# A change to a kernel

A Trainium2 kernel in Tile. Each change is traced through the code before it is run; then its result is given, and at the end why.

## The inputs

From the reference program:

~~~python
D_MODEL = 1024
BATCH = 1
SEQ = 2048
DEPTH = 2
GRID_W = 64
CTX_LEN = 256
HEAD_DIM = 64
BLOCK_Q = 128
ROPE_THETA = 10000.0
EPS = 1e-6
NEG_INF = -1e30
A_HEADS = 8
A_KV_HEADS = 2
B_HEADS = 8
NA_ROWS = 8
NA_COLS = 16
C_HEADS = 4
D_HEADS = 8
D_KV_HEADS = 2
D_WINDOW = 128
MIX_EVEN = (A_HEADS + B_HEADS) * HEAD_DIM
MIX_ODD = C_HEADS * 2 * HEAD_DIM + D_HEADS * HEAD_DIM
EVEN_SPLITS = (A_HEADS * HEAD_DIM, A_KV_HEADS * HEAD_DIM, A_KV_HEADS * HEAD_DIM,
               B_HEADS * HEAD_DIM, B_HEADS * HEAD_DIM, B_HEADS * HEAD_DIM, MIX_EVEN)
ODD_SPLITS = (C_HEADS * 2 * HEAD_DIM, C_HEADS * 2 * HEAD_DIM, C_HEADS * 2 * HEAD_DIM,
              D_HEADS * HEAD_DIM, D_KV_HEADS * HEAD_DIM, D_KV_HEADS * HEAD_DIM, MIX_ODD)
IN_EVEN = sum(EVEN_SPLITS)
IN_ODD = sum(ODD_SPLITS)
N_EVEN = (DEPTH + 1) // 2
N_ODD = DEPTH // 2
SCALE = HEAD_DIM ** -0.5
kernel_name = 'hybrid_prefix_dit_block'
_drawn_inputs = setup_inputs
def setup_inputs(seed: int = 0) -> dict:
    key = jax.random.key(seed)
    ks = jax.random.split(key, 17)
    f32 = jnp.float32
    def nrm(k, shape, s):
        return jax.random.normal(k, shape, f32) * s
    return {
        'x': nrm(ks[0], (BATCH, SEQ, D_MODEL), 1.0),
        'c': nrm(ks[1], (BATCH, D_MODEL), 1.0),
        'ctx': nrm(ks[2], (BATCH, CTX_LEN, D_MODEL), 1.0),
        'c_ctx': nrm(ks[3], (D_MODEL,), 1.0),
        'w_mod': nrm(ks[4], (DEPTH, D_MODEL, 3 * D_MODEL), 0.5 * D_MODEL ** -0.5),
        'b_mod': nrm(ks[5], (DEPTH, 3 * D_MODEL), 0.02),
        'w_in_even': nrm(ks[6], (N_EVEN, D_MODEL, IN_EVEN), D_MODEL ** -0.5),
        'w_out_even': nrm(ks[7], (N_EVEN, MIX_EVEN, D_MODEL), MIX_EVEN ** -0.5),
        'a_q_norm': 1.0 + nrm(ks[8], (N_EVEN, HEAD_DIM), 0.02),
        'a_k_norm': 1.0 + nrm(ks[9], (N_EVEN, HEAD_DIM), 0.02),
        'b_rpb': nrm(ks[10], (N_EVEN, B_HEADS, 2 * NA_ROWS - 1, 2 * NA_COLS - 1), 0.1),
        'w_in_odd': nrm(ks[11], (N_ODD, D_MODEL, IN_ODD), D_MODEL ** -0.5),
        'w_out_odd': nrm(ks[12], (N_ODD, MIX_ODD, D_MODEL), MIX_ODD ** -0.5),
        'c_lambda': nrm(ks[13], (N_ODD, 4, HEAD_DIM), 0.1),
        'c_subln': 1.0 + nrm(ks[14], (N_ODD, 2 * HEAD_DIM), 0.02),
        'd_sinks': nrm(ks[15], (N_ODD, D_HEADS), 0.5),
        'final_norm': 1.0 + nrm(ks[16], (D_MODEL,), 0.02),
    }
def setup_inputs(seed=0):
    import zlib
    import numpy as np
    out = dict(_drawn_inputs(seed))
    spreads = {}
    factors = {'ctx': 3.459,
     'b_mod': 4.96,
     'a_q_norm': 8.0,
     'a_k_norm': 8.0,
     'b_rpb': 42.059,
     'c_lambda': 8.0,
     'c_subln': 37.469,
     'd_sinks': 64.0,
     'final_norm': 8.107}
    for name, (base, spread) in spreads.items():
        noise = np.random.default_rng([zlib.crc32(name.encode()), seed]).standard_normal(out[name].shape)
        drawn = base * np.exp(spread * noise) if base else spread * noise
        out[name] = jnp.asarray(drawn.astype(out[name].dtype))
    for name, factor in factors.items():
        out[name] = (out[name] * factor).astype(out[name].dtype)
    return out
~~~

## The kernel

This version passes the check below. Parts that the changes do not touch are left out, as marked.

~~~python
import math
from contextlib import ExitStack
import concourse.bass as bass
import concourse.tile as tile
from concourse import mybir
from concourse.masks import make_identity
F32 = mybir.dt.float32
F16 = mybir.dt.float16
AF = mybir.ActivationFunctionType
ALU = mybir.AluOpType
AX = mybir.AxisListType
PSUM = bass.MemoryType.PSUM
DRAM = bass.MemoryType.DRAM
P = 128
DM = 1024
NLAT = 2048
NCTX = 256
NTOK = NLAT + NCTX
NT = NTOK // P
NPAIR = NT // 2
HD = 64
NIN = 3328
EPS = 1e-6
NEG = -1e30
# ... lines 25 to 37 stand in the diff
    lead = 1
    zact = True
    pinw = True
    hbufs = 4
    earlyA = 1000
    mp0 = 9
    mrate = 3
    xat = 3
# ... lines 46 to 52 stand in the diff
    pbufs = 3
    evac_act = True
    lvec = (4,)
    def __init__(self, ctx, nc, tc, I, out):
        self.ctx, self.nc, self.tc, self.I, self.out = ctx, nc, tc, I, out
        self.flip = 0
        self.consts()
    def pool(self, stack, name, bufs=1, space=None, side="left"):
        kw = {} if space is None else {"space": space}
        if space is None:
            kw["side"] = side
        if space != DRAM:
            kw["reuse_waits"] = "tile"
        return stack.enter_context(self.tc.tile_pool(name=name, bufs=bufs, **kw))
    def mm(self, out, l, r, s=True, e=True, skip=False):
        return self.nc.tensor.matmul(out=out, lhsT=l, rhs=r, start=s, stop=e, skip_group_check=skip)
    def consts(self):
        nc, I = self.nc, self.I
        cp = self.cp = self.pool(self.ctx, "const")
        dp = self.dp = self.pool(self.ctx, "scratch", space=DRAM)
        self.idf = cp.tile([P, P], F32, name="idf")
        make_identity(nc, self.idf)
        self.idh = cp.tile([P, P], F16, name="idh")
# ... lines 76 to 84 left out
        self.lnp = cp.tile([P, 1], F32, name="lnp")
# ... lines 86 to 91 left out
        self.rope_c = cp.tile([P, 16, HD], F32, name="rope_c")
        self.rope_s = cp.tile([P, 16, HD], F32, name="rope_s")
        self.qk = [dp.tile([26 if l else 26, P, NTOK], F16, name=f"qk{l}") for l in range(2)]
        self.v64 = [dp.tile([10 if l == 0 else 2, P, NT, 129], F16, name=f"v64_{l}") for l in range(2)]
# ... lines 96 to 99 left out
    def small(self, name, w=1):
        return self.smp.tile([P, w], F32, name=name, tag=f"s{w}_{name}")
# ... lines 102 to 104 left out
        nc, I = self.nc, self.I
# ... lines 106 to 112 left out
        ps = self.ptr.tile([P, 512], F32, name="ptr")
# ... lines 114 to 118 left out
        ps2 = self.ptr.tile([P, 512], F32, name="ptr")
# ... lines 120 to 122 left out
    def mod_cols(self, l, j, wp, on_pe):
# ... lines 124 to 144 left out
        ps = pool[0].tile([P, 512], F32, name=pool[1])
        for i, (l_, r_) in enumerate(terms):
            self.mm(ps[0:2, 0:256], l_, r_, i == 0, i == len(terms) - 1)
        m2 = wp.tile([2, 256], F32, name="m2", bufs=2)
        nc.vector.tensor_copy(out=m2, in_=ps[0:2, 0:256])
        pool = (self.ptr, "ptr") if l == 0 and j < 8 else (self.pO, "pO")
        ps2 = pool[0].tile([P, 512], F32, name=pool[1])
        for g in range(2):
            nc.tensor.transpose(out=ps2[:, 2 * g:2 * g + 2], in_=m2[:, g * P:(g + 1) * P], identity=self.idf[:2, :2])
        bias = self.bT[:, 24 * l + 2 * j:24 * l + 2 * j + 2].unsqueeze(2).broadcast_to([P, 2, 2])
        nc.vector.tensor_tensor(out=self.mod[l][:, 2 * j:2 * j + 2, :], in0=ps2[:, 0:4].rearrange("p (g a) -> p g a", a=2),
                                in1=bias, op=ALU.add)
    def mod_scales(self, l):
        nc = self.nc
        sc1 = self.small("sc1", 16)
        nc.vector.tensor_scalar(out=sc1.rearrange("p (a k) -> p k a", a=2), in0=self.mod[l][:, 8:16, :],
                                scalar1=1.0, scalar2=None, op0=ALU.add)
        sq = self.small("sq32", 32)
# ... lines 163 to 166 left out
        s = self.small("sqs")
        nc.vector.tensor_reduce(out=s, in_=sq, op=ALU.add, axis=AX.X)
        rs = self.small("hrs")
        self.norm_from_sum(s, self.hn[l], rs)
        nc.vector.tensor_scalar(out=self.sc[l].rearrange("p a k -> p (a k)"), in0=sc1, scalar1=rs, scalar2=T15,
                                op0=ALU.mult, op1=ALU.mult)
        self.shlast = nc.vector.tensor_scalar(out=self.sh[l].rearrange("p a k -> p k a"), in0=shv, scalar1=rs, scalar2=T15,
# ... lines 174 to 180 stand in the diff
        self.powm(rnorm, n2, 1)
        nc.vector.tensor_tensor(out=norm, in0=n2, in1=rnorm, op=ALU.mult)
    def rows(self, src, p, t):
        return src[(2 * p + t) * P:(2 * p + t + 1) * P, :]
    def src_rows(self, l, p, t):
        if l:
            return self.x1[p][t * P:(t + 1) * P, :]
        if p < NPAIR - 1:
            return self.I["x"][0, (2 * p + t) * P:(2 * p + t + 1) * P, :]
        return self.I["ctx"][0, t * P:(t + 1) * P, :]
# ... lines 191 to 194 left out
    def hT_load(self, l, p):
# ... lines 196 to 200 left out
        for t in range(2):
            xt = xp.tile([P, DM], F32, name=f"xt{t}" if first else "xt", bufs=1 if first else 4)
            self.xload[p] = nc.sync.dma_start(out=xt, in_=self.src_rows(l, p, t))
            for i in range(n):
                junk = xp.tile([P, DM // n], F16, name="xjunk", bufs=1)
                nc.scalar.activation(out=junk, in_=xt[:, i * DM // n:(i + 1) * DM // n], func=AF.Square,
                                     accum_out=ss[:, n * t + i:n * t + i + 1])
            xn.append(xt)
        if first:
            s2 = self.small("ss", 2)
            nc.vector.tensor_reduce(out=s2, in_=ss.rearrange("p (t i) -> p t i", i=2), op=ALU.add, axis=AX.X)
            ss = s2
        r = self.small("xr", 2)
        nc.vector.tensor_scalar(out=r, in0=ss, scalar1=1.0 / DM, scalar2=EPS, op0=ALU.mult, op1=ALU.add)
        rs = self.small("xrs", 2)
        self.powm(rs, r, 2)
        for t in range(2):
            nc.vector.tensor_scalar(out=xn[t], in0=xn[t], scalar1=rs[:, t:t + 1], scalar2=None, op0=ALU.mult)
        return xn
    def hT_make(self, l, p, xn, hp):
        nc = self.nc
# ... lines 222 to 230 stand in the diff
                    nc.tensor.transpose(out=ps[:, j * 256 + t * P:j * 256 + (t + 1) * P],
                                        in_=xn[t][:, k * P:(k + 1) * P], identity=self.idf)
            tf = self.xp.tile([P, 2, 256], F32, name="hf32", bufs=self.hbufs)
            for j in range(2):
                k = 2 * kk + j
                pv = ps[:, j * 256:(j + 1) * 256]
                scale, shift = self.sc[l][:, a, k:k + 1], self.sh[l][:, a, k:k + 1]
                if kk % 2:
                    nc.scalar.activation(out=tf[:, j], in_=pv, func=AF.Identity, scale=scale, bias=shift)
                else:
                    nc.vector.tensor_scalar(out=tf[:, j], in0=pv, scalar1=scale, scalar2=shift, op0=ALU.mult, op1=ALU.add)
            if kk % 2:
                nc.vector.tensor_copy(out=hT[:, 2 * kk:2 * kk + 2, 0], in_=tf)
            else:
                nc.scalar.copy(out=hT[:, 2 * kk:2 * kk + 2, 0], in_=tf)
            nc.gpsimd.tensor_tensor(out=hT[:, 2 * kk:2 * kk + 2, 1], in0=tf, in1=hT[:, 2 * kk:2 * kk + 2, 0],
                                    op=ALU.subtract)
        return hT
    def split_w(self, key, src, ncol, wp, tag):
# ... lines 250 to 252 left out
        tiles = [wp.tile([P, 2, ncol], F16, name=f"{tag}", tag=tag) for _ in range(8)]
# ... lines 254 to 259 left out
        rs = self.small("wrs")
# ... lines 261 to 269 left out
    def project(self, hT, W, pin):
        ps = self.pmm.tile([P, 512], F32, name="pmm")
        for t in range(2):
            o = ps[:, t * 256:(t + 1) * 256]
            sl = slice(t * P, (t + 1) * P)
# ... lines 275 to 290 left out
        ps = self.ptr.tile([P, 512], F32, name="ptr").bitcast(F16)
# ... lines 292 to 320 left out
        src = ps[:, :].rearrange("p (t x) -> p t x", t=2)[:, :, :nh * HD].rearrange("p t (h d) -> p t h d", d=HD)
# ... lines 322 to 334 left out
        src = ps[:, :].rearrange("p (t x) -> p t x", t=2)[:, :, :nh * HD].rearrange("p t (h d) -> p t h d", d=HD)
# ... lines 336 to 339 left out
        ms = self.small("msq", 8)
        nc.vector.tensor_scalar(out=ms[:, :2 * nh], in0=ssq[:, :2 * nh], scalar1=1.0 / HD, scalar2=self.epsA(key),
                                op0=ALU.mult, op1=ALU.add)
        rs = self.small("rsq", 8)
# ... lines 344 to 353 left out
        nc.scalar.copy(out=HL[:, :, :nh, 0], in_=xr)
# ... lines 355 to 369 left out
    def post_v(self, dst, p, ps, c0, nh, d, h0):
# ... lines 371 to 374 left out
        src = ps[:, :].rearrange("p (t x) -> p t x", t=2)[:, :, c0:c0 + nh * d].rearrange("p t (h d) -> p h t d", d=d)
# ... lines 376 to 380 left out
    def post_z(self, l, p, ps, c0, zs, gs):
        nc = self.nc
        th = self.tp.tile([P, 512], F32, name="zth", tag="rp1")
        nc.scalar.activation(out=th, in_=ps, func=AF.Tanh, scale=zs)
        zz = self.tp.tile([P, 512], F32, name="zz", tag="rp2")
        if self.zact:
            nc.scalar.activation(out=zz, in_=ps, func=AF.Copy, scale=gs)
        else:
            nc.vector.tensor_scalar(out=zz, in0=ps, scalar1=gs, scalar2=None, op0=ALU.mult)
        nc.vector.scalar_tensor_tensor(out=zz, in0=th, scalar=1.0, in1=zz, op0=ALU.add, op1=ALU.mult)
        nc.sync.dma_start(out=self.G[l][p * 256:(p + 1) * 256, c0:c0 + 256].rearrange("(t q) x -> q t x", t=2),
                          in_=zz.rearrange("q (t x) -> q t x", t=2))
    def col(self, name, w=1):
        return self.cp.tile([P, w], F32, name=name)
    def hf(self, l, key, c, name, extra=None):
        nc = self.nc
        t = self.col(name)
        nc.vector.tensor_scalar(out=t, in0=self.F[key], scalar1=self.hn[l], scalar2=c, op0=ALU.mult, op1=ALU.mult)
# ... lines 399 to 453 stand in the diff
        else:
# ... lines 455 to 541 stand in the diff
        nc = self.nc
# ... lines 543 to 612 stand in the diff
        Q2 = self.qp.tile([65, 256], F16, name="Q2")
        nc.sync.dma_start(out=Qt, in_=self.qk[l][unit, :, qb * 256:(qb + 1) * 256])
        nc.sync.dma_start(out=Q2[0:64], in_=self.qk[l][unit, 0:64, qb * 256:(qb + 1) * 256])
        self.Qcur = (Qt, Q2)
        yield
        Zs = []
        for t in range(2):
            mx = self.smf.tile([P, 5], F32, name="mx")
            for j in range(5):
                c, n = j * 512, min(512, NTOK - j * 512)
                ps = self.pM.tile([P, 512], F32, name="pM")
                self.mm(ps[:, :n], Qt[:, t * P:(t + 1) * P], KH[:, c:c + n])
                nc.vector.tensor_reduce(out=mx[:, j:j + 1], in_=ps[:, :n], op=ALU.max, axis=AX.X)
                yield
            m = self.smf.tile([P, 1], F32, name="m")
            nc.vector.tensor_reduce(out=m, in_=mx, op=ALU.max, axis=AX.X)
            Z = self.Z[self.zi % 4]
# ... lines 630 to 633 left out
        pz = self.pM.tile([P, 512], F32, name="pM")
# ... lines 635 to 637 left out
    def r_scores(self, g, Q, KH, KL, esc):
        nc = self.nc
        Qt, Q2 = Q
# ... lines 641 to 643 left out
        S = self.pSs[1].tile([P, 1024], F32, name="pS")
# ... lines 645 to 648 left out
        Pm = self.wp.tile([P, 1024], F32, name="Pm", bufs=self.pbufs)
        nc.scalar.activation(out=Pm[:, :n], in_=S[:, :n], func=AF.Exp, scale=esc[0], bias=self.lnp)
        H = self.wp.tile([P, 1024], F16, name="H", bufs=self.lag + 2)
        L = self.wp.tile([P, 1024], F16, name="L", bufs=self.lag + 2)
        nc.scalar.copy(out=H[:, :n], in_=Pm[:, :n])
# ... lines 654 to 656 left out
    def r_values(self, kts, H, L, Ov, V, d):
        for j, kt in enumerate(kts):
            for t in range(2):
                sl = slice(j * 256 + t * P, j * 256 + (t + 1) * P)
# ... lines 661 to 681 left out
                o = self.pO.tile([P, 512], F32, name="pO")
# ... lines 683 to 719 left out
    def out_pair(self, l, p, y2, W, gate, ks=range(8), src=None, xos=None, dst=None, base=0, maxima=None):
        nc = self.nc
        ks = list(ks)
        c0, c1 = (ks[0] - base) * P, (ks[-1] + 1 - base) * P
# ... lines 724 to 781 left out
        rs = self.small("frs")
# ... lines 783 to 789 left out
    def layer_front(self, l, stack):
        nc, I = self.nc, self.I
# ... lines 792 to 804 left out
        xns, W = {}, None
# ... lines 806 to 827 left out
        for ci, (name, c0) in enumerate(chunks):
# ... lines 829 to 842 left out
            for p in range(npair):
# ... lines 844 to 877 left out
                elif name == "kvd":
                    self.post_qk(1, p, ps, 2, 24, True)
                    self.post_v(self.v64[1], p, ps, 128, 2, 64, 0)
# ... lines 881 to 886 left out
                else:
                    self.post_z(l, p, ps, zi * 256, aux["zs"], aux["gs"])
            self.run_deferred()
            W = Wn
            if ci == (2 if l == 0 else 0):
                mods.drain()
                if l == 0:
                    self.mod_scales(1)
                xs.close()
# ... lines 896 to 902 stand in the diff
                self.hps[p] = self.pool(s, f"hT{l}_{p}", side="right")
            self.smp = self.pool(s, f"sm{l}", 4)
            vp = self.pool(s, f"vst{l}")
            self.tp = self.pool(s, f"t{l}", 2)
        else:
            for p in range(NPAIR - 1, 0, -1):
                self.hps[p] = self.pool(s, f"hT{l}_{p}")
            vp = self.pool(s, f"vst{l}")
            self.yp = self.pool(s, f"ya{l}", 2)
# ... lines 912 to 920 left out
        for w, nh in ((129, 4),) if l == 0 else ((129, 2), (257, 2)):
            self.vst[w] = [vp.tile([P, nh, 2, w], F16, name=f"vst{w}_{i}") for i in range(2 + l)]
            for v in self.vst[w]:
                self.nc.gpsimd.memset(v[:, :, :, w - 1:w], 1.0)
    def attn_pools(self, l, s):
# ... lines 926 to 940 stand in the diff
            if st == "q":
                if start in done:
                    acc += rate
                    while acc >= 1.0:
                        if next(attn, False) is not True:
# ... lines 946 to 948 left out
            else:
                done.add(st)
        for _ in attn:
            pass
    def dense_kv(self, l, unit, vsrc, h, pool, w, tag):
        nc = self.nc
        KH = pool.tile([P, NTOK], F16, name=f"KH{tag}")
        KL = pool.tile([65, NTOK], F16, name=f"KL{tag}")
# ... lines 957 to 962 left out
        V = pool.tile([P, NT, w], F16, name=f"V{tag}")
        nc.sync.dma_start(out=V, in_=vsrc[h])
        return KH, KL, V
    def layer0(self):
        nc, I = self.nc, self.I
        with ExitStack() as s:
# ... lines 969 to 987 left out
            def blocks():
                for half in range(2):
# ... lines 990 to 992 left out
                    for h in range(4 * half, 4 * half + 4):
# ... lines 994 to 999 left out
                        for n, blk in enumerate(self.b_head(h, e, e8)):
                            yield blk
                            if n % 2 == 0:
                                b = next(cx, None)
                                if b is not None:
                                    yield b
                                    if b[0] is None:
                                        b = next(cx, None)
                                        if b is not None:
                                            yield b
                for b in cx:
                    yield b
            def attn():
# ... lines 1013 to 1025 stand in the diff
            self.interleave(self.layer_front(0, s), attn(), done, "vb0", self.rate0)
        if self.upto == 1:
            return
        with ExitStack() as s:
            wo, kv = self.back_pools("A", s)
            K = {}
            def kvs(g):
                if g not in K:
                    K[g] = self.dense_kv(0, 8 + g, self.v64[0], g, kv[0], 129, g)
                return K[g]
            filler = Filler()
            gates = [None, None]
            def prep():
                with ExitStack() as s2:
                    self.wst = self.pool(s2, "wstA", 2)
                    yield from self.out_weights(0, wo)
# ... lines 1042 to 1058 left out
            def back(u):
                qb, h = u
                if h == 0:
                    ya = [self.yp.tile([P, DM], F32, name=f"ya{t}") for t in range(2)]
# ... lines 1063 to 1121 left out
        rs = self.small("wrs")
# ... lines 1123 to 1131 left out
        self.W = [wo.tile([P, 2, DM], F16, name=f"wo{k}") for k in range(8)]
# ... lines 1133 to 1153 left out
    def back_pools(self, tag, s):
# ... lines 1155 to 1159 left out
        self.pO = self.pool(s, f"pO{tag}", 1, PSUM)
# ... lines 1161 to 1164 left out
        self.yp = self.pool(s, f"y{tag}", 2)
# ... lines 1166 to 1169 left out
        if tag == "C":
            self.smp = self.pool(s, f"sm{tag}", 6, side="right")
        kv = [self.pool(s, f"kv{tag}", side="right")]
        self.wp = self.pool(s, f"wk{tag}", 3, side="right")
        if tag == "C":
            kv.append(self.pool(s, f"kv{tag}2", side="right"))
        self.Z = [zp.tile([P, 65], F16, name=f"Z{i}") for i in range(4)]
        for z in self.Z:
            nc.gpsimd.memset(z, 0.0)
        self.zi = 0
        return wo, kv
    def layer1(self):
        nc, I = self.nc, self.I
        with ExitStack() as s:
            self.front_pools(1, s)
            done = set()
            def blocks():
# ... lines 1187 to 1202 stand in the diff
        if self.upto == 3:
            return
        with ExitStack() as s:
            wo, kv = self.back_pools("C", s)
            lv = self.bcast(I["c_lambda"], 256, "lv", self.cp)
            lp = self.small("lp", 2)
# ... lines 1209 to 1211 left out
            nc.vector.tensor_reduce(out=lp, in_=pr, op=ALU.add, axis=AX.X)
            le = self.small("le", 2)
            nc.scalar.activation(out=le, in_=lp, func=AF.Exp)
            lam = self.col("lam")
            nc.vector.tensor_tensor(out=lam, in0=le[:, 1:2], in1=le[:, 0:1], op=ALU.subtract)
            nc.vector.tensor_scalar(out=lam, in0=lam, scalar1=-LAM0, scalar2=None, op0=ALU.add)
            sub = self.bcast(I["c_subln"], 128, "subln", self.cp)
# ... lines 1219 to 1226 left out
            K = {}
            def kvs(h):
                if h not in K:
                    K[h] = [self.dense_kv(1, 8 + 2 * h + m, None, 0, kv[h % 2], 0, m) for m in range(2)]
                    V = kv[h % 2].tile([P, NT, 257], F16, name="V")
# ... lines 1232 to 1309 left out
class Filler:
    def __init__(self):
        self.q = []
    def add(self, g):
# ... lines 1314 to 1324 left out
def dit_block(nc, tc, I, out, upto=9, dbg=None):
# ... lines 1326 to 1333 left out
_INS = ["x", "c", "ctx", "c_ctx", "w_mod", "b_mod", "w_in_even", "w_out_even", "a_q_norm", "a_k_norm", "b_rpb",
        "w_in_odd", "w_out_odd", "c_lambda", "c_subln", "d_sinks", "final_norm"]
def position_tables():
    import numpy as np
    f = np.float32
    t = np.arange(NLAT)
    inv = (f(10000.0) ** (-np.arange(16, dtype=f) / f(16))).astype(f)
    ar = (t // 64).astype(f)[:, None] * inv
    ac = (t % 64).astype(f)[:, None] * inv
    rc = np.concatenate([np.cos(ar), np.cos(ar), np.cos(ac), np.cos(ac)], 1).astype(f)
    rs = np.concatenate([-np.sin(ar), np.sin(ar), -np.sin(ac), np.sin(ac)], 1).astype(f)
    lay = lambda a: np.ascontiguousarray(a.reshape(16, P, HD).transpose(1, 0, 2))
    c = np.arange(64)
    c0 = np.clip(c - 8, 0, 48)
# ... lines 1348 to 1364 stand in the diff
    with tile.TileContext(nc, schedule_with_timeline_sim=True) as tc:
        dit_block(nc, tc, I, out)
    r = run_bass_kernel_spmd(nc, [arrays], core_ids=[0])
    return r.results[0]["out"]
~~~

## The check

Each version is built for the chip and then run in the instruction-level simulator with its race detector on. The run must end, and the outputs must be finite and agree with the reference within bounds. A version can fail by a data race, a semaphore race, a deadlock, NaN or inf, wrong values, a read of memory that it has not written, or a refusal by the build. The simulator fills memory that was never written with NaN and refuses most reads of bytes that still belong to an earlier tile. Tile gives a tile its slot at its first write; tiles of one tag take their slots in the order in which the code first writes them, while other ready work may be reordered; a deadlock over slots is found when the kernel is built. The race detector takes semaphore waits and drains, with what follows from them, as order. Queue order serves between TensorE's matmuls and transposes, except in the row-tile case below; on another engine it does not order a compute instruction's write after an earlier compute instruction's read, whatever the distance. It also counts as data races, when nothing orders them, two engines on one PSUM bank and 32-partition quadrant, reads included; two matmuls from different row tiles of one tiling mode into one bank and quadrant; and two Pool instructions in which different Q7 cores both read or both write the same 16 partitions, the cores being counted from each operand's start partition. A wait on an engine's compute instruction covers its earlier compute instructions. Most reads of SBUF or PSUM bytes last written under another tensor's name are refused, padding included.

## Change 1, to the kernel above

~~~diff
--- before.py
+++ after.py
@@ -25,13 +25,17 @@
 LNP = math.log(16.0)
 T15 = 2.0 ** 15
 LAM0 = 0.8 - 0.6 * math.exp(-0.3)
+PIECES = [(0, 1024), (1024, 1024), (2048, 256)]
 class Build:
     rate0 = 0.69
     rate1 = 0.65
     rateA = 1.02
     rateA1 = 1.06
     rateA0 = 0.65
-    depth = 2
+    depth = 4
+    sbufs = 2
+    hact = True
+    ybufs = 2
     early = 1000
     paced = ((0, 8), (1, 4))
     mbufs = 4
@@ -46,7 +50,7 @@
     wat = 3
     dvec = ()
     rateC = 0.5
-    rateE = 2.3
+    rateE = 2.0
     lag = 3
     pin = False
     boost = 60
@@ -174,7 +178,7 @@
                                 op0=ALU.mult, op1=ALU.mult)
     def norm_from_sum(self, part, norm, rnorm, pool="ptr"):
         nc = self.nc
-        ps = getattr(self, pool).tile([P, 512], F32, name=pool)
+        ps = getattr(self, pool).tile([P, 1024 if pool == "pT" else 512], F32, name=pool)
         self.mm(ps[:, 0:1], self.ones, part)
         n2 = self.small("n2")
         nc.vector.tensor_scalar(out=n2, in0=ps[:, 0:1], scalar1=1e-24, scalar2=None, op0=ALU.max)
@@ -222,9 +226,9 @@
         hT = hp.tile([P, 8, 2, 256], F16, name=f"hT{p}")
         a = 1 if p == NPAIR - 1 else 0
         for kk in range(4):
-            if kk == 0:
-                ps2 = self.pS.tile([P, 1024], F32, name="pS")
-            ps = ps2[:, kk * 512:kk * 512 + 512] if kk < 2 else self.pT.tile([P, 512], F32, name="pT")
+            if kk % 2 == 0:
+                ps2 = self.pT.tile([P, 1024], F32, name="pT") if kk else self.pS.tile([P, 1024], F32, name="pS")
+            ps = ps2[:, kk % 2 * 512:kk % 2 * 512 + 512]
             for j in range(2):
                 for t in range(2):
                     k = 2 * kk + j
@@ -399,55 +403,63 @@
         if extra is not None:
             nc.vector.tensor_tensor(out=t, in0=t, in1=extra, op=ALU.mult)
         return t
-    def t_block(self, Q, qs, segs, parts, W, vs, esc, out, sink=None):
-        nc = self.nc
+    def t_block(self, Q, qs, segs, parts, tiles, nadd, add, esc, out, sink=None):
+        nc = self.nc
+        n = len(tiles)
         S = self.pS.tile([P, 1024], F32, name="pS")
-        for kh, kl, c, n in segs:
-            self.mm(S[:, c:c + n], Q[:, qs], kh, True, False)
-            self.mm(S[:, c:c + n], Q[0:64, qs], kl, False, True)
-        Sb = self.ap.tile([P, 832], F32, name="Sb", bufs=self.depth + 1)
+        for kh, c, w in segs:
+            self.mm(S[:, c:c + w], Q[:, qs], kh)
         ms = self.small("ms", 2)
-        for j, (c, n, bias) in enumerate(parts):
-            nc.vector.tensor_tensor_reduce(out=Sb[:, c:c + n], in0=S[:, c:c + n], in1=bias, scale=1.0, scalar=-3e38,
-                                           op0=ALU.add, op1=ALU.max, accum_out=ms[:, j:j + 1])
+        for j, (c, w, bias) in enumerate(parts):
+            if bias is None:
+                nc.vector.tensor_reduce(out=ms[:, j:j + 1], in_=S[:, c:c + w], op=ALU.max, axis=AX.X)
+            else:
+                nc.vector.tensor_tensor_reduce(out=S[:, c:c + w], in0=S[:, c:c + w], in1=bias, scale=1.0, scalar=-3e38,
+                                               op0=ALU.add, op1=ALU.max, accum_out=ms[:, j:j + 1])
         m = ms[:, 0:1]
         if len(parts) == 2:
             nc.vector.tensor_tensor(out=m, in0=m, in1=ms[:, 1:2], op=ALU.max)
-        nb = self.small("nb")
+        Z = self.Z[self.zi % 4]
+        self.zi += 1
         if sink is None:
-            nc.vector.tensor_scalar(out=nb, in0=m, scalar1=esc[1], scalar2=LNP, op0=ALU.mult, op1=ALU.add)
+            nc.vector.tensor_scalar(out=Z[:, 64:65], in0=m, scalar1=-1.0 / T15, scalar2=None, op0=ALU.mult)
         else:
             m2 = self.small("m2")
             nc.vector.scalar_tensor_tensor(out=m2, in0=m, scalar=esc[0], in1=sink, op0=ALU.mult, op1=ALU.max)
-            nc.vector.tensor_scalar(out=nb, in0=m2, scalar1=-1.0, scalar2=LNP, op0=ALU.mult, op1=ALU.add)
-            es = self.small("es")
+            nc.vector.tensor_scalar(out=Z[:, 64:65], in0=m2, scalar1=esc[2], scalar2=None, op0=ALU.mult)
+            nb = self.small("nb")
+            nc.vector.tensor_scalar(out=nb, in0=Z[:, 64:65], scalar1=esc[3], scalar2=LNP, op0=ALU.mult, op1=ALU.add)
+            es = self.ap.tile([P, 1], F32, name="es", bufs=6)
             nc.scalar.activation(out=es, in_=sink, func=AF.Exp, bias=nb)
-        Pm = Sb
-        nc.scalar.activation(out=Pm[:, :W], in_=Sb[:, :W], func=AF.Exp, scale=esc[0], bias=nb)
-        H = self.ap.tile([P, 832], F16, name="Ph", bufs=self.depth + 1)
-        L = self.ap.tile([P, 832], F16, name="Pl", bufs=self.depth + 1)
-        nc.vector.tensor_copy(out=H[:, :W], in_=Pm[:, :W])
-        nc.gpsimd.tensor_tensor(out=L[:, :W], in0=Pm[:, :W], in1=H[:, :W], op=ALU.subtract)
         yield
-        n = len(vs)
-        full = W // P
-        TT = self.ap.tile([P, 2, 896], F16, name="PTs")
-        for x, src in enumerate((H, L)):
-            PT = self.pT.tile([P, 512], F32, name="pT").bitcast(F16)
-            for j in range(n):
-                w = min(P, W - j * P)
-                nc.tensor.transpose(out=PT[:w, j * P:(j + 1) * P], in_=src[:, j * P:j * P + w], identity=self.idh)
-            nc.scalar.copy(out=TT[:, x, :full * P], in_=PT[:, :full * P])
-            if full < n:
-                nc.vector.tensor_copy(out=TT[:64, x, full * P:n * P], in_=PT[:64, full * P:n * P])
+        Q2 = self.ap.tile([65, P], F16, name="Q2", bufs=3)
+        nc.gpsimd.tensor_copy(out=Q2[0:64], in_=Q[0:64, qs])
+        pz = self.pO.tile([P, 512], F32, name="pO")
+        self.mm(pz[0:65, 0:P], Z, self.idh)
+        nc.vector.tensor_copy(out=Q2[64:65], in_=pz[64:65, 0:P])
+        yield
+        T = self.pT.tile([P, 1024], F32, name="pT")
+        for j, (kh, kl, v) in enumerate(tiles):
+            o = T[:, j * P:(j + 1) * P]
+            self.mm(o, kh, Q[:, qs], True, False)
+            self.mm(o, kl, Q2, False, True)
+        Sb = self.ap.tile([P, 896], F32, name="Sb", bufs=self.sbufs)
+        a = nadd * P
+        if nadd:
+            nc.vector.tensor_tensor(out=Sb[:, :a], in0=T[:, :a], in1=add, op=ALU.add)
+            nc.scalar.activation(out=Sb[:, :a], in_=Sb[:, :a], func=AF.Exp, scale=esc[0], bias=self.lnp)
+        nc.scalar.activation(out=Sb[:, a:n * P], in_=T[:, a:n * P], func=AF.Exp, scale=esc[0], bias=self.lnp)
+        H = self.ap.tile([P, 896], F16, name="Ph", bufs=3)
+        L = self.ap.tile([P, 896], F16, name="Pl", bufs=3)
+        (nc.scalar.copy if self.hact else nc.vector.tensor_copy)(out=H[:, :n * P], in_=Sb[:, :n * P])
+        nc.gpsimd.tensor_tensor(out=L[:, :n * P], in0=Sb[:, :n * P], in1=H[:, :n * P], op=ALU.subtract)
         yield
         O = self.pO.tile([P, 512], F32, name="pO")
-        for j in range(n):
-            v, r = vs[j]
+        for j, (kh, kl, v) in enumerate(tiles):
             sl = slice(j * P, (j + 1) * P)
-            self.mm(O[:, 0:65], TT[:r, 0, sl], v[:r, 64:129], j == 0, False)
-            self.mm(O[:, 0:64], TT[:r, 0, sl], v[:r, 0:64], False, False)
-            self.mm(O[:, 0:65], TT[:r, 1, sl], v[:r, 64:129], False, j == n - 1)
+            self.mm(O[:, 0:65], H[:, sl], v[:, 64:129], j == 0, False)
+            self.mm(O[:, 0:64], H[:, sl], v[:, 0:64], False, False)
+            self.mm(O[:, 0:65], L[:, sl], v[:, 64:129], False, j == n - 1)
         r = self.small("r")
         if sink is None:
             nc.vector.reciprocal(out=r, in_=O[:, 64:65])
@@ -455,87 +467,103 @@
             nc.vector.tensor_tensor(out=r, in0=O[:, 64:65], in1=es, op=ALU.add)
             nc.vector.reciprocal(out=r, in_=r)
         nc.vector.tensor_scalar(out=out, in0=O[:, 0:64], scalar1=r, scalar2=None, op0=ALU.mult)
-    def load_k(self, l, unit, pool, rows=64):
-        nc = self.nc
-        KH = pool.tile([P, NTOK], F16, name="KH")
-        KL = pool.tile([65, NTOK], F16, name="KL")
-        nc.sync.dma_start(out=KH[0:64], in_=self.qk[l][unit, 0:64])
-        nc.sync.dma_start(out=KH[64:128], in_=self.qk[l][unit, 0:64])
-        nc.sync.dma_start(out=KL[0:64], in_=self.qk[l][unit, 64:128])
-        if rows == 65:
-            nc.gpsimd.memset(KL[64:65], T15)
-        return KH, KL
-    def load_q(self, l, unit, pool):
-        Q = pool.tile([P, NTOK], F16, name="Q")
-        n = NTOK if l == 0 else NLAT
-        self.nc.sync.dma_start(out=Q[:, :n], in_=self.qk[l][unit, :, :n])
-        return Q
-    def load_v(self, src, h, pool, w=129):
-        V = pool.tile([P, NT, w], F16, name="V")
-        self.nc.sync.dma_start(out=V, in_=src[h])
-        return V
-    def segs(self, KH, KL, k0, c0, n):
+    def load_kq(self, l, unit, name):
+        nc, r = self.nc, []
+        for i, (c, n) in enumerate(PIECES if l == 0 or name == "K" else PIECES[:2]):
+            src = self.qk[l][unit, :, c:c + n]
+            t = self.kp.tile([P, n], F16, name=f"{name}{i}", bufs=1 + i // 2)
+            if name == "Q":
+                nc.sync.dma_start(out=t, in_=src)
+                r.append(t)
+                continue
+            nc.sync.dma_start(out=t[0:64], in_=src[0:64])
+            nc.sync.dma_start(out=t[64:128], in_=src[0:64])
+            kl = self.kp.tile([65, n], F16, name=f"KL{i}", bufs=1 + i // 2)
+            nc.sync.dma_start(out=kl[0:64], in_=src[64:128])
+            nc.gpsimd.memset(kl[64:65], T15)
+            r.append((t, kl))
+        return r
+    def load_v(self, src, h):
+        r = []
+        for i, (c, n) in enumerate(PIECES):
+            t = self.kp.tile([P, n // P, 129], F16, name=f"V{i}", bufs=1 + i // 2)
+            self.nc.sync.dma_start(out=t, in_=src[h, :, c // P:(c + n) // P])
+            r.append(t)
+        return r
+    def segs(self, K, k0, c0, n):
         r, c = [], c0
         while c < c0 + n:
-            w = min(c0 + n, (c // 512 + 1) * 512) - c
             k = k0 + c - c0
-            r.append((KH[:, k:k + w], KL[0:64, k:k + w], c, w))
+            p0, pn = PIECES[k // 1024]
+            w = min(c0 + n - c, (c // 512 + 1) * 512 - c, p0 + pn - k)
+            r.append((K[k // 1024][0][:, k - p0:k - p0 + w], c, w))
             c += w
         return r
+    def tiles(self, K, V, js):
+        r = []
+        for j in js:
+            i, o = j // 8, j % 8
+            kh, kl = K[i]
+            r.append((kh[:, o * P:(o + 1) * P], kl[:, o * P:(o + 1) * P], V[i][:, o]))
+        return r
     def b_bias(self, h, esc8):
         nc = self.nc
-        raw = self.bp.tile([P, 14, 64], F32, name="braw")
-        for b in range(2):
-            src = bass.AP(tensor=self.rpad.tensor, offset=self.rpad.offset + (h * 15 + 1 - b) * 64 * 127 + 63,
-                          ap=[[126, 64], [64 * 127, 14], [1, 64]])
-            nc.sync.dma_start(out=raw[b * 64:(b + 1) * 64], in_=src)
-        UE, UI = self.UE, self.UI
-        nc.vector.scalar_tensor_tensor(out=UE[:, 4:18], in0=raw, scalar=esc8,
-                                       in1=self.mask_e.unsqueeze(1).broadcast_to([P, 14, 64]),
-                                       op0=ALU.mult, op1=ALU.add)
-        nc.vector.scalar_tensor_tensor(out=UI[:, 4:13], in0=raw[:, 2:11], scalar=esc8,
-                                       in1=self.mask_e.unsqueeze(1).broadcast_to([P, 9, 64]), op0=ALU.mult, op1=ALU.add)
-        nc.gpsimd.memset(UI[0:64, 12], NEG)
-        nc.gpsimd.memset(UI[64:128, 4], NEG)
-        return UE.rearrange("p e k -> p (e k)"), UI.rearrange("p e k -> p (e k)")
+        for t in range(2):
+            rpad = self.rpad[t]
+            raw = self.bp.tile([P, 14, 64], F32, name="braw")
+            for b in range(2):
+                src = bass.AP(tensor=rpad.tensor, offset=rpad.offset + (h * 15 + 1 - b) * 64 * 127 + 63,
+                              ap=[[126, 64], [64 * 127, 14], [1, 64]])
+                nc.sync.dma_start(out=raw[b * 64:(b + 1) * 64], in_=src)
+            mask = self.mask_e[:, t].unsqueeze(1)
+            UE, UI, c, n = ((self.UE[:, 4:18], self.UI[:, 4:13], 2, 9), (self.VE, self.VI, 2, 10))[t]
+            nc.vector.scalar_tensor_tensor(out=UE, in0=raw, scalar=esc8, in1=mask.broadcast_to([P, 14, 64]),
+                                           op0=ALU.mult, op1=ALU.add)
+            nc.vector.scalar_tensor_tensor(out=UI, in0=raw[:, c:c + n], scalar=esc8, in1=mask.broadcast_to([P, n, 64]),
+                                           op0=ALU.mult, op1=ALU.add)
+        nc.gpsimd.memset(self.UI[0:64, 12], NEG)
+        nc.gpsimd.memset(self.UI[64:128, 4], NEG)
+        nc.gpsimd.memset(self.VI[64:128, 0:2], NEG)
+        nc.gpsimd.memset(self.VI[0:64, 0], NEG)
+        nc.gpsimd.memset(self.VI[0:64, 9], NEG)
+        return [t.rearrange("p e k -> p (e k)") for t in (self.UE, self.UI, self.VE, self.VI)]
     def b_tables(self):
         nc = self.nc
         self.UE = self.bp.tile([P, 22, 64], F32, name="bue")
         self.UI = self.bp.tile([P, 13, 64], F32, name="bui")
+        self.VE = self.bp.tile([P, 14, 64], F32, name="bve")
+        self.VI = self.bp.tile([P, 10, 64], F32, name="bvi")
         nc.gpsimd.memset(self.UE[:, 0:4], 0.0)
         nc.gpsimd.memset(self.UE[:, 18:22], 0.0)
         nc.gpsimd.memset(self.UI[:, 0:4], 0.0)
     def b_head(self, h, esc, esc8):
         nc = self.nc
-        KH, KL = self.load_k(0, 18 + h, self.kp)
-        Q = self.load_q(0, 10 + h, self.kp)
-        V = self.load_v(self.v64[0], 2 + h, self.kp)
-        UE, UI = self.b_bias(h, esc8)
+        K = self.load_kq(0, 18 + h, "K")
+        Q = self.load_kq(0, 10 + h, "Q")
+        V = self.load_v(self.v64[0], 2 + h)
+        UE, UI, VE, VI = self.b_bias(h, esc8)
         yb = self.yp.tile([P, NT, HD], F32, name="yb")
-        cv = [(V[:, 16], P), (V[:, 17], P)]
+        cs, ct = self.segs(K, NLAT, 0, 256), self.tiles(K, V, (16, 17))
         for i in range(18):
+            nadd, add = 0, None
             if i >= 16:
-                segs, vs, W = self.segs(KH, KL, NLAT, 0, 256), cv, 256
-                parts = [(0, 256, UE[:, 0:256])]
+                segs, tiles, parts = cs, ct, [(0, 256, None)]
             elif 2 <= i <= 13:
-                W = 832
-                segs = self.segs(KH, KL, NLAT, 0, 256) + self.segs(KH, KL, P * i - 256, 256, 576)
-                vs = cv + [(V[:, i - 2 + j], P) for j in range(4)] + [(V[:, i + 2], 64)]
+                segs = cs + self.segs(K, P * i - 256, 256, 576)
                 parts = [(0, 832, UI)]
+                tiles, nadd, add = self.tiles(K, V, range(i + 2, i - 3, -1)) + ct, 5, VI
             else:
                 t0 = 0 if i < 2 else 12
-                W = 768
                 e0 = 256 + (2 * t0 - 2 * i + 6) * 64
-                wv = [(V[:, t0 + j], P) for j in range(4)]
                 if i == 0:
-                    segs = self.segs(KH, KL, t0 * P, 0, 512) + self.segs(KH, KL, NLAT, 512, 256)
-                    vs, parts = wv + cv, [(0, 768, UE[:, e0:e0 + 768])]
+                    segs = self.segs(K, t0 * P, 0, 512) + self.segs(K, NLAT, 512, 256)
+                    parts = [(0, 768, UE[:, e0:e0 + 768])]
                 else:
-                    segs = self.segs(KH, KL, NLAT, 0, 256) + self.segs(KH, KL, t0 * P, 256, 512)
-                    vs = cv + wv
-                    parts = [(0, 768, UE[:, 0:768])] if i == 15 else \
-                        [(0, 256, UE[:, 0:256]), (256, 512, UE[:, e0:e0 + 512])]
-            yield self.t_block(Q, slice(i * P, (i + 1) * P), segs, parts, W, vs, esc, yb[:, i]), None
+                    segs = cs + self.segs(K, t0 * P, 256, 512)
+                    parts = [(0, 768, UE[:, 0:768])] if i == 15 else [(0, 256, None), (256, 512, UE[:, e0:e0 + 512])]
+                f0 = (6 - 2 * (t0 + 3 - i)) * 64
+                tiles, nadd, add = self.tiles(K, V, range(t0 + 3, t0 - 1, -1)) + ct, 4, VE[:, f0:f0 + 512]
+            yield self.t_block(Q[i // 8], slice(i % 8 * P, (i % 8 + 1) * P), segs, parts, tiles, nadd, add, esc, yb[:, i]), None
         yield None, lambda: nc.sync.dma_start(
             out=self.y[0][:, 512 + h * HD:512 + (h + 1) * HD].rearrange("(i q) d -> q i d", q=P), in_=yb)
     def a_ctx(self, esc):
@@ -543,70 +571,74 @@
         c = slice(NLAT, NTOK)
         for g in range(2):
             KH = self.cxp.tile([P, NCTX], F16, name="cKH", bufs=1)
-            KL = self.cxp.tile([64, NCTX], F16, name="cKL", bufs=1)
+            KL = self.cxp.tile([65, NCTX], F16, name="cKL", bufs=1)
             V = self.cxp.tile([P, 2, 129], F16, name="cV", bufs=1)
             nc.sync.dma_start(out=KH[0:64], in_=self.qk[0][8 + g, 0:64, c])
             nc.sync.dma_start(out=KH[64:128], in_=self.qk[0][8 + g, 0:64, c])
-            nc.sync.dma_start(out=KL, in_=self.qk[0][8 + g, 64:128, c])
+            nc.sync.dma_start(out=KL[0:64], in_=self.qk[0][8 + g, 64:128, c])
+            nc.gpsimd.memset(KL[64:65], T15)
             nc.sync.dma_start(out=V, in_=self.v64[0][g, :, 16:18])
+            tiles = [(KH[:, j * P:(j + 1) * P], KL[:, j * P:(j + 1) * P], V[:, j]) for j in range(2)]
             for h in range(4 * g, 4 * g + 4):
                 Q = self.cxp.tile([P, NCTX], F16, name="cQ")
                 nc.sync.dma_start(out=Q, in_=self.qk[0][h, :, c])
                 yb = self.cxp.tile([P, 2, HD], F32, name="cyb")
                 for i in range(2):
-                    yield self.t_block(Q, slice(i * P, (i + 1) * P), [(KH, KL, 0, 256)],
-                                       [(0, 256, self.UE[:, 0:4].rearrange("p e k -> p (e k)"))], 256,
-                                       [(V[:, 0], P), (V[:, 1], P)], esc, yb[:, i]), None
+                    yield self.t_block(Q, slice(i * P, (i + 1) * P), [(KH, 0, 256)], [(0, 256, None)], tiles, 0, None, esc,
+                                       yb[:, i]), None
                 yield None, lambda h=h, yb=yb: nc.sync.dma_start(
                     out=self.y[0][NLAT:NTOK, h * HD:(h + 1) * HD].rearrange("(i q) d -> q i d", q=P), in_=yb)
     def d_head(self, g, hq, KV, esc):
         nc = self.nc
-        KH, KL, V = KV
+        K, V = KV
         h = 4 * g + hq
-        Q = self.load_q(1, 16 + h, self.kp)
+        Q = self.load_kq(1, 16 + h, "Q")
         yb = self.yp.tile([P, NT, HD], F32, name="yb")
         sink = self.sinks[:, h:h + 1]
         for i in range(16):
             lo, hi = max(i - 1, 0), min(i + 1, 15)
-            n = hi - lo + 1
-            win = n * P
-            cv = [(V[:, 16], P), (V[:, 17], P)]
-            wv = [(V[:, lo + j], P) for j in range(n)]
+            win = (hi - lo + 1) * P
             if i == 0:
-                segs = self.segs(KH, KL, 0, 0, win) + self.segs(KH, KL, NLAT, win, 256)
-                vs, m0 = wv + cv, 384
+                segs, m0 = self.segs(K, 0, 0, win) + self.segs(K, NLAT, win, 256), 384
             else:
-                segs = self.segs(KH, KL, NLAT, 0, 256) + self.segs(KH, KL, lo * P, 256, win)
-                vs, m0 = cv + wv, 0
+                segs, m0 = self.segs(K, NLAT, 0, 256) + self.segs(K, lo * P, 256, win), 0
             W = win + 256
-            yield self.t_block(Q, slice(i * P, (i + 1) * P), segs, [(0, W, self.mask_d[:, m0:m0 + W])], W, vs, esc,
-                               yb[:, i], sink), None
+            side = [j for j in (i - 1, i + 1) if 0 <= j < 16]
+            add = self.mask_t if len(side) == 2 else self.mask_t[:, P:2 * P] if i == 0 else self.mask_t[:, 0:P]
+            yield self.t_block(Q[i // 8], slice(i % 8 * P, (i % 8 + 1) * P), segs, [(0, W, self.mask_d[:, m0:m0 + W])],
+                               self.tiles(K, V, side + [i, 16, 17]), len(side), add, esc, yb[:, i], sink), None
         yield None, lambda: nc.sync.dma_start(
             out=self.y[1][0:NLAT, 512 + h * HD:512 + (h + 1) * HD].rearrange("(i q) d -> q i d", q=P), in_=yb[:, 0:16])
     def pipeline(self, blocks):
-        prev = []
+        q = []
+        def turn():
+            if len(q) >= 1 and q[-1]:
+                next(q[-1][0])
+            if len(q) >= 2 and q[-2]:
+                next(q[-2][0])
+            yield True
+            if len(q) >= self.depth:
+                b = q.pop(0)
+                if b:
+                    for _ in b[0]:
+                        pass
+                    for f in b[1]:
+                        f()
+                yield True
         for blk, after in blocks:
             if blk is None:
-                if prev:
-                    prev[-1][1].append(after)
+                if q:
+                    q[-1][1].append(after)
                 else:
                     after()
                 continue
             next(blk)
             yield True
-            if len(prev) == self.depth:
-                yield from self.finish_block(prev.pop(0))
-            prev.append((blk, []))
-        while prev:
-            yield from self.finish_block(prev.pop(0))
-    def finish_block(self, prev):
-        next(prev[0])
-        yield True
-        for _ in prev[0]:
-            pass
-        for f in prev[1]:
-            f()
-        yield True
+            yield from turn()
+            q.append((blk, []))
+        while any(q):
+            yield from turn()
+            q.append(None)
     def r_front(self, l, unit, qb, KH):
         nc = self.nc
         Qt = self.qp.tile([P, 256], F16, name="Qt")
@@ -896,7 +928,7 @@
             yield name
     def front_pools(self, l, s):
         for n in (("pS", "pT", "pmm", "ptr", "pO"), ("pmm", "pS", "pT", "pO", "ptr"))[l]:
-            setattr(self, n, self.pool(s, f"{n}{l}", 2 if n in ("pmm", "pT") else 1, PSUM))
+            setattr(self, n, self.pool(s, f"{n}{l}", 2 if n == "pmm" else 1, PSUM))
         self.hps = {}
         if l == 0:
             for p in range(NPAIR):
@@ -926,15 +958,22 @@
         side = ("left", "right")[l]
         self.kp = self.pool(s, f"kv{l}", side=side)
         self.ap = self.pool(s, f"at{l}", 2, side=side)
+        self.Z = [self.ap.tile([P, 65], F16, name=f"Zb{i}", bufs=1) for i in range(4)]
+        for z in self.Z:
+            self.nc.gpsimd.memset(z, 0.0)
+        self.zi = 0
         if l == 0:
-            self.yp = self.pool(s, f"ya{l}", 2, side=side)
+            self.yp = self.pool(s, f"ya{l}", self.ybufs, side=side)
     def esc(self, name, l, kq, kk):
         nc = self.nc
         e = self.hf(l, kq, 0.125 * 2.0 ** -30, f"esc_{name}", self.F[kk])
         nc.vector.tensor_tensor(out=e, in0=e, in1=self.hn[l], op=ALU.mult)
         n = self.col(f"nesc_{name}")
-        nc.vector.tensor_scalar(out=n, in0=e, scalar1=-1.0, scalar2=None, op0=ALU.mult)
-        return e, n
+        nc.vector.tensor_scalar(out=n, in0=e, scalar1=T15, scalar2=None, op0=ALU.mult)
+        r = self.col(f"resc_{name}")
+        nc.vector.reciprocal(out=r, in_=n)
+        nc.vector.tensor_scalar(out=r, in0=r, scalar1=-1.0, scalar2=None, op0=ALU.mult)
+        return e, None, r, n
     def interleave(self, front, attn, done, start, rate):
         acc = 0.0
         for st in front:
@@ -1013,13 +1052,16 @@
                 self.attn_pools(0, s)
                 self.bp = self.pool(s, "bias")
                 self.cxp = self.pool(s, "cx", 2)
-                self.mask_e = self.bp.tile([P, 64], F32, name="mask_e")
+                self.mask_e = self.bp.tile([P, 2, 64], F32, name="mask_e")
                 nc.sync.dma_start(out=self.mask_e, in_=I["mask_e"])
-                rp = self.bp.tile([120, 127], F32, name="rp")
-                nc.vector.memset(rp, 0.0)
-                nc.sync.dma_start(out=rp[:, 48:79], in_=I["b_rpb"].rearrange("o h r c -> (o h r) c"))
-                self.rpad = self.dp.tile([120, 64, 127], F32, name="rpad")
-                nc.sync.dma_start(out=self.rpad, in_=rp.unsqueeze(1).broadcast_to([120, 64, 127]))
+                self.rpad = []
+                for t, name in enumerate(("b_rpb", "b_rpb_r")):
+                    rp = self.bp.tile([120, 127], F32, name="rp")
+                    nc.vector.memset(rp, 0.0)
+                    nc.sync.dma_start(out=rp[:, 48:79], in_=I[name].rearrange("o h r c -> (o h r) c"))
+                    rpad = self.dp.tile([120, 64, 127], F32, name=f"rpad{t}")
+                    nc.sync.dma_start(out=rpad, in_=rp.unsqueeze(1).broadcast_to([120, 64, 127]))
+                    self.rpad.append(rpad)
                 self.b_tables()
                 yield True
                 yield from self.pipeline(blocks())
@@ -1187,16 +1229,17 @@
                 for g in range(2):
                     assert f"qd{g}" in done
                     e = self.esc(f"d{g}", 1, f"1qd{g}", "1kvd")
-                    KH, KL = self.load_k(1, 24 + g, self.kp)
-                    V = self.load_v(self.v64[1], g, self.kp)
+                    K, V = self.load_kq(1, 24 + g, "K"), self.load_v(self.v64[1], g)
                     for hq in range(4):
-                        yield from self.d_head(g, hq, (KH, KL, V), e)
+                        yield from self.d_head(g, hq, (K, V), e)
             def attn():
                 self.attn_pools(1, s)
                 bp = self.maskp
                 self.mask_d = bp.tile([P, 896], F32, name="mask_d")
                 nc.sync.dma_start(out=self.mask_d, in_=I["mask_d"])
                 self.sinks = self.bcast(I["d_sinks"], 8, "sinks", bp)
+                self.mask_t = self.kp.tile([P, 256], F32, name="mask_t")
+                nc.sync.dma_start(out=self.mask_t, in_=I["mask_t"])
                 yield True
                 yield from self.pipeline(blocks())
             self.interleave(self.layer_front(1, s), attn(), done, "qd0", self.rate1)
@@ -1348,17 +1391,19 @@
     kc = np.arange(64)
     ok = (kc[None] >= c0[:, None]) & (kc[None] < c0[:, None] + 16)
     me = np.where(ok, 0, NEG).astype(f)
-    me = np.concatenate([me, me], 0)
+    me = np.stack([np.concatenate([me, me], 0), np.concatenate([me.T, me.T], 0)], 1)
     q = np.arange(P)[:, None]
     j = np.arange(3 * P)[None] - P
     md = np.where(np.abs(q - j) <= 128, 0, NEG).astype(f)
-    return {"rope_c": lay(rc), "rope_s": lay(rs), "mask_e": me, "mask_d": np.concatenate([np.zeros((P, 256), f), md, np.zeros((P, 256), f)], 1)}
+    mt = np.concatenate([np.where(q >= j[:, P:2 * P], 0, NEG), np.where(q <= j[:, P:2 * P], 0, NEG)], 1).astype(f)
+    return {"mask_t": mt, "rope_c": lay(rc), "rope_s": lay(rs), "mask_e": me, "mask_d": np.concatenate([np.zeros((P, 256), f), md, np.zeros((P, 256), f)], 1)}
 def kernel(**inputs):
     import numpy as np
     import concourse.bacc as bacc
     from concourse.bass_utils import run_bass_kernel_spmd
     nc = bacc.Bacc("TRN2", target_bir_lowering=False, num_devices=1)
     arrays = {n: np.ascontiguousarray(inputs[n]) for n in _INS}
+    arrays["b_rpb_r"] = np.ascontiguousarray(arrays["b_rpb"][:, :, ::-1, ::-1])
     arrays.update(position_tables())
     I = {n: nc.dram_tensor(n, a.shape, mybir.dt.from_np(a.dtype), kind="ExternalInput").ap() for n, a in arrays.items()}
     out = nc.dram_tensor("out", (1, NLAT, DM), F32, kind="ExternalOutput").ap()
~~~

### Trace

1. Hunks in order.
- Constants: `PIECES`, `depth` 2→4, `sbufs`, `hact`, `ybufs`, `rateE`.
- `norm_from_sum`: a pT tile is now 1024 wide.
- `hT_make`: kk 0,1 use pS and kk 2,3 use one two-bank pT.
- `t_block`: scores for the max, Z through the PE into Q2 row 64, transposed scores T, exp, H/L used directly as lhsT.
- `load_kq`, `load_v`, `segs`, `tiles`: K, KL and V in three pieces, Q in three in layer 0 and in two in layer 1.
- `b_bias`, `b_tables`: VE and VI added.
- `b_head`, `a_ctx`, `d_head`: new arguments.
- `pipeline`: four stages.
- `front_pools`: pT has one buffer.
- `attn_pools`: four Z tiles. `esc`: a 4-tuple.
- Masks: `mask_e` [P,2,64], `mask_t`, and `b_rpb_r` with a second rpad.

2. PSUM count. pS takes 2 banks, pT 1×2, pmm 2×1, ptr 1 and pO 1, which makes 8. In `hT_make`, kk=2 and kk=3 take columns 0:512 and 512:1024 of pT, one bank each. No slice crosses a bank.

3. Is T legal? Interior n=7, so the columns are 0..895 of 1024, and each 128-column slice stays inside one bank. Each slice runs `True, False` then `False, True` before the next start. The Trainium skill's page on PSUM says a start clears the bank's bits and not its data, so finished slices survive. DVE reads T[:, :640] while ACT reads T[:, 640:896], both in bank 1. Tile serializes two engines on one bank within a tensor, so this gives a wait and not a collision.

4. In-place `tensor_tensor_reduce` on S: one PSUM input, an SBUF bias, fp32 output to PSUM. The write is 4 bytes wide and there is only one PSUM tensor input. This is legal.

5. Does Q2 carry −m? Z[:,64] = −m/2^15 in fp16 and Z[:,0:64] is zero from the memset. `self.mm(pz[0:65, 0:P], Z, self.idh)` gives Z transposed, with row 64 copied to `Q2[64:65]`. `kl` row 64 is T15, so kl·Q2 adds −m. Rows 0:64 give kl·q_hi, and kh against Q (hi, lo) gives the rest. The fp16 rounding of m is common to numerator and denominator. With a sink, Z = −m2/(e·T15), and nb = Z·(e·T15)+LNP is read back from the rounded Z. Hence `es` uses the same shift. The max omits kl, a relative error near 2^-12, so exp overshoots 16 only slightly and fp16 H holds it. The question of overflow in Z: normalized q and k appear bounded by 2^15, so m/2^15 is at most about 2^15. The scaling lines are omitted, but the printed T15 factors agree with this.

6. VE orientation. raw[b*64+kc, e, qc] reads reversed row 1−b+e and column 63+qc−kc. Undoing the reversal gives column offset kc−qc and dr = 6+b−e. The query row minus the key tile's base row is therefore e−6, so tile j needs e = 2(i−j)+6 and +7. Descending j makes e contiguous. `f0` for i=0 gives e 0..7, i=1 gives 2..9, i=14 gives 4..11, and i=15 gives 6..13, inside 14. The mask is me.T, [key, query].

7. VI. Tiles i+2..i−2 need e 2..11, which is `raw[:, 2:12]`, 10 entries. Slot 0 (key rows 4+b, query row 0) is invalid for both b. Slot 1 is invalid for b=1. Slot 9 (rows −4+b, query row 1) is invalid for b=0. The memsets set [64:128, 0:2], [0:64, 0] and [0:64, 9], which is exactly that set. Slot 8 is valid throughout.

8. D mask. Tile i−1: distance 128+q−k ≤ 128 needs partition ≥ free, the first half. Tile i+1 needs partition ≤ free, the second half. i=0 takes `mask_t[:, P:2 * P]` and i=15 takes the first half. Both agree with `side`.

9. `segs` by hand. i=6: k0=512, c0=256, n=576. Widths are min(576,256,512)=256, then min(320,512,256)=256, then 64 from piece 1, summing to 576. i=13 ends at 1984. NLAT//1024=2 picks the context piece.

10. Pipeline. Block n runs stage 1, then n−1 stage 2, n−2 stage 3, and n−4 finishes. Three yields in `t_block` match. H and L are live for n−2, n−3 and n−4, three buffers, and n−5 finished in the previous turn. es is live for five blocks at most, with 6 buffers. Z is read in stage 2, with four tiles. Drain: [a,b,c,d] → [b,c,d,None] → … d gets stage 3 on the second turn and all finish. In the main loop `q[-1]` is never None, so `append(after)` is safe.

11. The sharp question: VE/VI are single tiles, and stage 3 reads them two turns late. Does `b_bias` for head h+1 overwrite them in program order before block 15 of head h reads? With a context block between: sequence 15, 16, cx, 17. Block 15's stage 3 is coded in the turn of cx. Without cx, it falls in the turn of 17, since q[-2]=15. Either way it comes before the next head's `b_bias`. Blocks 16, 17 and cx have nadd=0. The margin is exactly enough, and the order of code closes it.

12. Slots with one buffer. New K1/V1/Q1 tiles may wait for late stages of head h blocks. The new block 0 uses pieces 0 and 2 only, and piece 2 has two buffers. D group 1: K1 waits for block 15's stage 3, which needs only pT, whose tile precedes later ones in code. cKH/cKL/cV for g=1 wait for an old context block whose remaining stages precede the new ones in pT, Q2 and Ph; in pO the new block's `pz` comes before the old block's O, but that `pz` does not need cV. The new S holds pS, which those stages do not need. No cycle appears.

13. New operands. Pool copies SBUF to SBUF (`Q2[0:64]`) and never touches PSUM. VI halves are disjoint, and the VI base is written by DVE. Row 64 of KL and Q2 is written before its matmul. `mask_t` and `b_rpb_r` are in `arrays`.

14. kp grows by about 2 KiB, the bias pool by about 6.4 KiB, and ap shrinks by about 7.4 KiB (PTs gone, Sb three to two). Net growth is small and the total cannot be formed. Any remaining users of `esc[1]`, now None, would lie in omitted lines; the printed back path `r_scores` uses `esc[0]`.

15. Weighing. No fault was followed to an end. The riskiest new access is the stage 3 read of VE/VI against the next head's rewrite, closed by `if len(q) >= 2 and q[-2]:` running for block 15 before the head ends. What remains is SBUF space and omitted users. The forecast is a pass.

Verdict before the run: it passes the check (chance of passing: 80 in 100).

### Result

The version passed the check.

## Why change 1 passed

A near version deadlocked:

~~~text
DeadlockException: Deadlock detected!
Tile Q0_4766 (needed by I-4767, InstDMACopy from kernel.py::476) is waiting for a slot of tag 'Q0' (without tag= or offset=, a tile's tag is its name) of pool 'kv0' (bufs=1); all of that tag's slots are held by Q0_3172.
Tile Q1_4768 (needed by I-4769, InstDMACopy from kernel.py::476) is waiting for a slot of tag 'Q1' (without tag= or offset=, a tile's tag is its name) of pool 'kv0' (bufs=1); all of that tag's slots are held by Q1_3174.
[cut]
~~~

From that version to this one:

~~~diff
--- before.py
+++ after.py
@@ -407,5 +407,4 @@
         nc = self.nc
         n = len(tiles)
-        H = self.ap.tile([P, 896], F16, name="Ph", bufs=3)
         S = self.pS.tile([P, 1024], F32, name="pS")
         for kh, c, w in segs:
@@ -416,5 +415,5 @@
                 nc.vector.tensor_reduce(out=ms[:, j:j + 1], in_=S[:, c:c + w], op=ALU.max, axis=AX.X)
             else:
-                nc.vector.tensor_tensor_reduce(out=H[:, c:c + w], in0=S[:, c:c + w], in1=bias, scale=1.0, scalar=-3e38,
+                nc.vector.tensor_tensor_reduce(out=S[:, c:c + w], in0=S[:, c:c + w], in1=bias, scale=1.0, scalar=-3e38,
                                                op0=ALU.add, op1=ALU.max, accum_out=ms[:, j:j + 1])
         m = ms[:, 0:1]
@@ -451,4 +450,5 @@
             nc.scalar.activation(out=Sb[:, :a], in_=Sb[:, :a], func=AF.Exp, scale=esc[0], bias=self.lnp)
         nc.scalar.activation(out=Sb[:, a:n * P], in_=T[:, a:n * P], func=AF.Exp, scale=esc[0], bias=self.lnp)
+        H = self.ap.tile([P, 896], F16, name="Ph", bufs=3)
         L = self.ap.tile([P, 896], F16, name="Pl", bufs=3)
         (nc.scalar.copy if self.hact else nc.vector.tensor_copy)(out=H[:, :n * P], in_=Sb[:, :n * P])
~~~

The place that the differing lines change is tag `Ph`, `bufs=3`, in a pipeline that holds up to five blocks. In the passing code `H` is first written by the copy from `Sb` in stage 3. In the turn of block n that is H of n-2, beside n-3 and n-4, so three slots are enough. S is overwritten in place, in `out=S[:, c:c + w]`.

The near version wrote the unused sum to `out=H[:, c:c + w]` in stage 1, so each biased block took its Ph slot two turns earlier. In a run of biased blocks, H(n) needs the slot of H(n-3), which the value matmuls O(n-3) release. O(n-3) needs the only `pO` buffer, and the code writes `pz` of block n into that tag before it. `pz` needs Z(n), and Z(n) needs the maximum that the instruction writing H(n) produces. That is a cycle.

The message shows `Q0_4766` and `Q1_4768` in `kv0` waiting for the slots of `Q0_3172` and `Q1_3174`. These are likely the next head's loads behind a stalled head. The list is cut and no Ph or pO pair is printed, so the inner cycle comes from the code. The deciding rule, that a slot is taken at first write and in code order within a tag, is the stated rule of the check. The build stopped, so nothing reached a chip.

The trace in hindsight. Step 10 decided it: "H and L are live for n-2, n-3 and n-4, three buffers" recounts correctly, and it is the property that the near version broke. It did not follow the pO order of `pz` and O. Step 15 ranked VE/VI as the riskiest access instead; that order also holds.

Step 12 is too narrow in "needs only pT": the T matmuls of that stage also read Q2, whose row 64 comes through `pz` in the single `pO` buffer. The conclusion holds, because that `pz` is coded before the new group's.

Step 14 is false in "the bias pool by about 6.4 KiB": VE 3584, VI 2560 and `mask_e` 256 bytes make 6400 bytes, which is 6.25 KiB.

Step 5's bound on Z rested on left-out scaling lines ("appear bounded"), and step 14 left space and other users of `esc[1]` open. The pass settles these for this check's inputs. It settles nothing about a chip, where this version was not run.

To carry over. When a change deepens a software pipeline or moves a tile's first write to an earlier stage, recount the live blocks per tag from that first write. Then follow whether the release needs a single-buffer tag that the waiting block must write first.
